# A change to a kernel

A Trainium2 kernel in raw Bass. Each change is traced through the code before it is run; then its result is given, and at the end why.

## The inputs

From the reference program:

~~~python
D_MODEL = 1024
BATCH = 1
SEQ = 256
DEPTH = 2
MIX_WIDTH = 2 * D_MODEL
RET_WIDTH = MIX_WIDTH // 4
SSD_WIDTH = MIX_WIDTH // 2
FOX_WIDTH = MIX_WIDTH // 4
RET_HEAD_DIM = 128
RET_HEADS = RET_WIDTH // RET_HEAD_DIM
SSD_HEAD_DIM = 64
SSD_HEADS = SSD_WIDTH // SSD_HEAD_DIM
SSD_GROUPS = 2
SSD_STATE = 128
CONV_K = 4
CONV_DIM = SSD_WIDTH + 2 * SSD_GROUPS * SSD_STATE
FOX_HEAD_DIM = 64
FOX_HEADS = FOX_WIDTH // FOX_HEAD_DIM
CHUNK = 128
Q_BLOCK = 128
ROPE_BASE = 10000.0
EPS = 1e-6
IN_SIZES = (RET_WIDTH, RET_WIDTH, RET_WIDTH, RET_WIDTH,
            CONV_DIM, SSD_HEADS, SSD_WIDTH,
            FOX_WIDTH, FOX_WIDTH, FOX_WIDTH, FOX_WIDTH,
            FOX_HEADS)
N_IN = sum(IN_SIZES)
IN_OFFSETS = tuple(int(v) for v in np.cumsum(IN_SIZES)[:-1])
GRID_W = 64
CTX_LEN = 256
CONV_DIM_2 = 512
CONV_K_2 = 31
MLSTM_HEADS = 4
MLSTM_DIM = 1024
MLSTM_HEAD_DIM = MLSTM_DIM // MLSTM_HEADS
MLSTM_CHUNK = 64
M_INIT = -1e30
ATTN_HEADS = 8
ATTN_KV_HEADS = 2
def setup_inputs(seed=0):
    out = dict(first_inputs(seed))
    for name, value in second_inputs(seed + 1).items():
        if name != "x":
            out[name + "_2"] = value
    return out
def setup_inputs(seed=0):
    import zlib
    import numpy as np
    out = dict(_drawn_inputs(seed))
    spreads = {}
    factors = {'norm_g': 5.324,
     'conv_b': 6.723,
     'd_skip': 9.439,
     'ssd_norm_g': 8.0,
     'b_forget': 3.666,
     'norm1_w_2': 7.552,
     'norm2_w_2': 6.51,
     'branch_gate_b_2': 8.0,
     'conv_dw_b_2': 8.0,
     'conv_ln_w_2': 8.0,
     'conv_ln_b_2': 8.0,
     'mlstm_norm_w_2': 8.0,
     'q_norm_w_2': 8.0,
     'k_norm_w_2': 8.0,
     'ffn_conv_b_2': 7.051}
    for name, (base, spread) in spreads.items():
        noise = np.random.default_rng([zlib.crc32(name.encode()), seed]).standard_normal(out[name].shape)
        drawn = base * np.exp(spread * noise) if base else spread * noise
        out[name] = jnp.asarray(drawn.astype(out[name].dtype))
    for name, factor in factors.items():
        out[name] = (out[name] * factor).astype(out[name].dtype)
    return out
~~~

## The kernel

This version passes the check below. Parts that the changes do not touch are left out, as marked.

~~~python
from contextlib import ExitStack
import numpy as np
import concourse.bass as bass
from concourse import mybir
F32 = mybir.dt.float32
F32R = mybir.dt.float32r
I32 = mybir.dt.int32
ALU = mybir.AluOpType
ACT = mybir.ActivationFunctionType
AX_X = mybir.AxisListType.X
P = 128
D = 1024
KT = D // P
SEQ = 256
CTX = 256
DEPTH = 2
# ... lines 17 to 26 left out
CONV_K, CONV_T = 4, 12
# ... lines 28 to 37 left out
D_FF = 2816
# ... lines 39 to 55 stand in the diff
CONST1 = {"ret": (0, RET_HEADS * CAUSAL), "mask": (RET_HEADS * CAUSAL, CAUSAL), "fox": ((RET_HEADS + 1) * CAUSAL, CAUSAL)}
N_CONST1 = (RET_HEADS + 2) * CAUSAL
def shape_constants():
    c = np.zeros((P, N_CONST), np.float32)
    def put(name, a):
        c[:, CONST[name][0]:CONST[name][0] + CONST[name][1]] = a
# ... lines 62 to 66 left out
    for name, half in (("rota", 64), ("rotb", 32)):
# ... lines 68 to 80 left out
    t = np.arange(SEQ)
    ang = np.concatenate([(t // 64)[:, None].astype(f) * inv, (t % 64)[:, None].astype(f) * inv], 1)
    put("axc", np.cos(ang).astype(f).T[p % 32])
# ... lines 84 to 89 stand in the diff
        g = np.log(1.0 - 2.0 ** (-5.0 - h))
        w = np.where(lag >= 0, np.exp(g * np.maximum(lag, 0)), 0.0)
        d[:, h * CAUSAL:(h + 1) * CAUSAL] = np.concatenate([w, w[:, :P]], 1)
    low = (p[:, None] <= p[None, :])
# ... lines 94 to 98 left out
for _l in range(DEPTH):
# ... lines 100 to 103 left out
    PARAM_ROWS[f"p2b_{_l}"] = [("conv_dw_w_2", 124)]
# ... lines 105 to 141 stand in the diff
    def whole(name, a, l, c0, r0=0, nk=KT, n=256):
        return name, [(nk, 0, n, rows(a, l, r0, nk, c0, n))]
    for l in range(DEPTH):
        for s in range(2):
            yield whole(("rv", l, s), w["w_in"], l, RV + s * 256)
        yield ("dtf", l), [(KT, 0, 16, rows(w["w_in"], l, 0, KT, DTO, 16)), (KT, 16, 8, rows(w["w_in"], l, 0, KT, FO, 8))]
        for part, off, n in (("fv", FV, 2), ("rq", RQ, 2), ("rk", RK, 2), ("xbc", XBC, 6), ("fq", FQ, 2), ("fk", FK, 2)):
            for s in range(n):
                yield whole((part, l, s), w["w_in"], l, off + s * 256)
        for part, s in SSD_GATES:
            yield whole((part, l, s), w["w_in"], l, {"z": ZO, "rg": RG, "fg": FG}[part] + s * 256)
        for half in range(2):
            for s in range(4):
                yield whole(("wo", 1, l, s, half), w["w_out"], l, s * 256, half * D)
    for l in range(DEPTH):
        yield whole(("akv", l, 0), w["w_in_2"], l, AK)
        for s in range(2):
            yield whole(("cug", l, s), w["w_in_2"], l, CU + 512 + s * 256)
            yield whole(("cua", l, s), w["w_in_2"], l, CU + s * 256)
        yield whole(("mg", l), w["w_in_2"], l, MG, n=16)
        for part, off, n in (("mk", MK, 4), ("aq", AQ, 2), ("mq", MQ, 4), ("mv", MV, 4)):
            for s in range(n):
                yield whole((part, l, s), w["w_in_2"], l, off + s * 256)
        for s in range(4):
            yield whole(("mo", l, s), w["w_in_2"], l, MO + s * 256)
        gates, outs = [], []
        for b, (name, nk) in enumerate((("w_conv_out_2", 4), ("w_attn_out_2", 4), ("w_mlstm_out_2", 8))):
            gate = (0, 2, 1)[b]
            for s in range(4):
                gates.append(whole(("bg", l, b, s), w["w_in_2"], l, BG + gate * D + s * 256))
                outs.append(whole(("bo", l, b, s), w[name], l, s * 256, nk=nk))
        yield from gates[:3]
        for n in range(12):
            yield from (gates[n + 1:n + 2] if n > 1 else []) + [outs[n]]
        for s in range(4):
            yield whole(("wo", 2, l, s, 0), w["w_out_2"], l, s * 256)
        for s in range(11):
            yield whole(("upa", l, s), w["ffn_w_up_2"], l, s * 256)
            yield whole(("upg", l, s), w["ffn_w_up_2"], l, D_FF + s * 256)
        for s in range(4):
            for part, nk in enumerate((8, 8, 6)):
                yield whole(("down", l, s, part), w["ffn_w_down_2"], l, s * 256, part * D, nk)
SPLIT_BUFS = 3
GATES_WHOLE = 3
def split_part(name):
# ... lines 187 to 199 left out
        return "down", name[1]
# ... lines 201 to 208 stand in the diff
        self.n, self.seen = 0, {}
    def step(self, *names):
        self.n += 1
        for name in names:
            self.found[name] = (self.key, self.n)
        return self.sems[self.key], 1
    def wait_ge(self, sem, value):
        if self.seen.get(id(sem), 0) < value:
            self.eng.wait_ge(sem, value)
            self.seen[id(sem)] = value
def program(nc, w, out, known):
    found = {}
    units = {}
    ctx = ExitStack()
# ... lines 223 to 230 stand in the diff
            with ExitStack() as inner:
                if at:
                    inner.enter_context(nc.sbuf_tensor(f"ahead_{len(laid)}_{at}", [P, at], F32))
# ... lines 234 to 240 left out
        ring_low = under([P, RING, KT * 256])
        ring = sb("ring", [P, RING, KT * 256])
# ... lines 243 to 251 stand in the diff
        gain2 = sb("gain2", [P, DEPTH, 2, KT, 2])
        dskip = sb("dskip", [P, DEPTH, KT])
# ... lines 254 to 286 left out
        def const(name):
            at, n = CONST[name]
            return cst[:, at:at + n]
        def col(group, name):
            at = 0
            for x, n in PARAM_ROWS[group]:
                if x == name:
                    return cols[:, GROUPS.index(group), at:at + n]
                at += n
            raise KeyError(name)
# ... lines 297 to 302 stand in the diff
        q1, k1 = A(RET_HEADS, SEQ), A(RET_HEADS, SEQ)
# ... lines 304 to 329 left out
        R = Carve(xs_at)
        rot_a, rot_b = R(2, 512), R(2, 512)
# ... lines 332 to 337 left out
        S = Carve(xpad_at)
# ... lines 339 to 345 stand in the diff
        glup = B(DW_T, 2, SEQ + DW_K - 1)
        assert B.at == CACC_AT
# ... lines 348 to 401 left out
        slots = list(weight_slots(w))
# ... lines 403 to 417 left out
        def half_low(n):
# ... lines 419 to 429 stand in the diff
            if known is None:
                return sems["pe"], 0
            key, value = known[name]
            return sems[key], value
        @block.sync
        def _(sync):
            sp = Steps(sync, None, sems, found)
            counts = {}
            def load(key, dst, src, *names):
                sync.dma_start(dst, src, allow_slow_non_contiguous=key == "small").then_inc(sems[key], 16)
                counts[key] = counts.get(key, 0) + 16
                for name in names:
                    found[name] = (key, counts[key])
            def load_slot(n):
                name, parts = slots[n]
                if n >= RING:
                    sp.wait_ge(*when(("used", slots[n - RING][0])))
                for nk, c0, nn, src in parts:
                    load(f"ring{n % RING}", slot_view(name)[:, 0:nk, c0:c0 + nn], src, ("slot", name))
            def load_rows(g, group):
# ... lines 450 to 452 left out
                for name, n in PARAM_ROWS[group]:
                    name, _, part = name.partition(":")
# ... lines 455 to 470 left out
                    load(key, prow[at:at + n, g, :], src)
                    at += n
# ... lines 473 to 486 stand in the diff
                load("small", fbias[:, l:l + 1], w["b_forget"][l].rearrange("(h o) -> h o", o=1))
                load("small", mgb[:, l, :], w["mlstm_gate_b_2"][l].rearrange("(g h) -> h g", h=4))
# ... lines 489 to 492 left out
            for n in range(RING, len(slots)):
                if slots[n][0] == ("akv", 0, 0):
                    sp.wait_ge(*when(("used", ("wo", 1, DEPTH - 1, 3, 0))))
# ... lines 496 to 501 left out
# ... lines 502 to 512 stand in the diff
                    pe.wait_ge(*when(("read", bank_owner[b])))
                bank_owner[b] = name
# ... lines 515 to 522 stand in the diff
                return tensor.matmul(o, a, b, start=first, stop=last)
            def strip(o, wt, j, rhs, nk=KT, first=True, last=True, k0=0):
# ... lines 525 to 527 left out
            def split_strip(o, name, j, lo, low=h_low, k0=0, first=True, last=True, end=TT, high=None, parts=None):
# ... lines 529 to 531 left out
                parts = parts or phase
# ... lines 533 to 535 left out
                for k in range(nk):
                    pe.wait_ge(*when(("h_high",) + parts + (k0 + k,)))
# ... lines 538 to 541 left out
                for k in range(nk):
# ... lines 543 to 562 stand in the diff
                u = unit(("rows", g))
# ... lines 564 to 578 stand in the diff
                    pe.wait_ge(*when(("sq1", l, t)))
# ... lines 580 to 588 stand in the diff
                    u = unit(name)
                    for j in range(2):
                        i = split_strip(u[:, j * SEQ:(j + 1) * SEQ], name, j, 0, one_low, end=SEQ)
                        i.then_inc(*pe.step(("used_half", half_no[name, j]), *([("used", name), ("full", name)] if j else [])))
# ... lines 593 to 595 left out
                def project_tok(part, n):
                    for s in range(n):
                        wt = take((part, l, s))
# ... lines 599 to 605 left out
                wt = take(("dtf", l))
# ... lines 607 to 706 left out
                    tensor.transpose(u[:, SEQ:CAUSAL], s[:, SEQ:CAUSAL], ident).then_inc(*pe.step(("full", ("foxt", l, h))))
# ... lines 708 to 716 left out
                for i2 in range(2):
                    u = unit(("retq", l, i2))
                    pe.wait_ge(*when(("retsq", l, i2)))
# ... lines 720 to 725 stand in the diff
                    i = mm(u[:, 0:SEQ], ones, xconv[:, t, :], t == 0, t == KT - 1)
                i.then_inc(*pe.step(("full", ("ssdq", l))))
                def project_out(s, half, j):
# ... lines 729 to 734 left out
                    i.then_inc(*pe.step(("used_half", half_no[name, j]), *([("full", ("wo1", l, s, half)), ("used", name)] if j else [])))
# ... lines 736 to 754 left out
            for t in range(KT):
                u = unit(("ctx", t))
                for b in range(2):
# ... lines 758 to 764 stand in the diff
# ... lines 765 to 770 left out
                wt = take(("akv", l, 0))
# ... lines 772 to 792 left out
                def project_values(n):
                    s, b2, b = n // 4, n // 2 % 2, n % 2
                    wt = take(("mv", l, s)) if n % 4 == 0 else slot_view(("mv", l, s))
# ... lines 796 to 878 left out
                def project_mo(t):
                    wt = take(("mo", l, t // 2)) if t % 2 == 0 else slot_view(("mo", l, t // 2))
# ... lines 881 to 913 left out
                def m_values(hd, d):
                    if d == 0:
                        order = [(0, [(lo, TT)]), (1, [(max(lo, P), TT)]), (2, [(2 * P, TT)]), (3, [(3 * P, TT)])]
                    elif lo == 0:
                        order = [(1, [(0, TT)]), (0, [(0, P), (CTX, TT)]), (3, [(CTX, TT)]), (2, [(CTX, 3 * P)])]
                    else:
                        order = [(1, [(CTX, TT)]), (0, [(CTX, TT)]), (3, [(CTX, TT)]), (2, [(CTX, 3 * P)])]
# ... lines 921 to 949 left out
                def branch_gate(n):
# ... lines 951 to 954 left out
                    wt = take(("bg", l, b, s))
# ... lines 956 to 973 left out
                for b, (high, low, parts) in enumerate(((None, None, None), (att_tiles, att_low, ("att", l)), (mh_tiles, mh_low, ("mh", l)))):
                    for s in range(4):
# ... lines 976 to 981 left out
                        wt = take(name)
# ... lines 983 to 1000 left out
                for s in range(11):
                    for part in ("upa", "upg"):
# ... lines 1003 to 1005 left out
                        wt = take((part, l, s))
# ... lines 1007 to 1012 left out
                for s in range(4):
                    us = [unit(("down", l, 2 * s + j)) for j in range(2)]
                    for part, nk in enumerate((8, 8, 6)):
                        wt = take(("down", l, s, part))
# ... lines 1017 to 1040 left out
        def bank(name):
            return ps[:, units[name], :]
        def full(name):
            return ("full", name)
        def read(name):
            return ("read", name)
        @block.scalar
        def _(scalar):
            a = Steps(scalar, "act", sems, found)
            def rms_root(unit_name, o, n, name, lo=0, hi=None):
# ... lines 1051 to 1057 stand in the diff
                    split_next[0] += 1
                    a.wait_ge(*when(("slot", split_halves[m][0])))
                    if m >= SPLIT_BUFS:
                        a.wait_ge(*when(("used_half", m - SPLIT_BUFS)))
                    scalar.activation(half_high(m), half_raw(m), ACT.Copy).then_inc(*a.step(("w_high", m)))
# ... lines 1063 to 1072 stand in the diff
                    a.wait_ge(*when(("xn1", l, t)))
                    scalar.activation(h1[:, t, :], h1[:, t, :], ACT.Identity, scale=gain1[:, l, t:t + 1], bias=mod1[:, l, t:t + 1]).then_inc(*a.step(("h1", l, t)))
# ... lines 1075 to 1078 left out
                for s in range(2):
                    a.wait_ge(*when(full(("rv", l, s))))
# ... lines 1081 to 1100 left out
                for s in range(2):
                    high_parts(one, half_no[("rq", l, 0), s])
                    a.wait_ge(*when(full(("fv", l, s))))
                    scalar.activation(fv[:, :, s * 256:(s + 1) * 256], bank(("fv", l, s)).rearrange("p (a b) -> p a b", a=2), ACT.Copy).then_inc(*a.step(("fv", l, s), read(("fv", l, s))))
                for part, dst, scale in (("rq", q1, 1.0), ("rk", k1, RET_DH ** -0.5)):
                    for s in range(2):
# ... lines 1107 to 1111 left out
                        scalar.activation(dst[:, 2 * s:2 * s + 2, :].rearrange("p a b -> p (a b)"), bank((part, l, s)), ACT.Copy, scale=scale).then_inc(*a.step(("raw" + part[1], l, s), read((part, l, s))))
# ... lines 1113 to 1118 stand in the diff
                        a.wait_ge(*when(("foxpT", l - 1, FOX_HEADS - 1)))
                        a.wait_ge(*when(("pads", l)))
# ... lines 1121 to 1130 stand in the diff
                    a.wait_ge(*when(("conv", l, t)))
                    scalar.activation(xconv[:, t, :], xconv[:, t, :], ACT.Silu, bias=col(g1, "conv_b")[:, t:t + 1]).then_inc(*a.step(("xconv", l, t)))
                for b in range(2):
                    for half in range(2):
                        a.wait_ge(*when(full(("xst", l, b, half))))
                        a.wait_ge(*when(("roped", l, "k", 1)))
                        scalar.activation(xs_tok[:, b, half * 512:(half + 1) * 512], bank(("xst", l, b, half)), ACT.Copy).then_inc(*a.step(("xst", l, b, half), read(("xst", l, b, half))))
                for i2 in range(2):
                    a.wait_ge(*when(("reto", l, i2)))
                    scalar.activation(k1[:, 2 * i2:2 * i2 + 2, :], q1[:, 2 * i2:2 * i2 + 2, :], ACT.Square).then_inc(*a.step(("retsq", l, i2)))
# ... lines 1141 to 1146 stand in the diff
# ... lines 1147 to 1159 left out
                for t in range(KT):
                    a.wait_ge(*when(("u", l, t)))
# ... lines 1162 to 1167 stand in the diff
                    for t in range(t0, t1):
                        a.wait_ge(*when(("mixed", l, t)))
                        scalar.activation(mixed_high[t // KT][:, t % KT, :], mixed[:, t, :], ACT.Copy).then_inc(*a.step(("h_high", "wo1", l, t)))
# ... lines 1171 to 1193 left out
            def second_layer(l):
# ... lines 1195 to 1222 left out
                mix = ("mix", l)
# ... lines 1224 to 1334 left out
                def branch_gate(n):
                    b, t = n // KT, n % KT
                    gate = (0, 2, 1)[b]
                    if n // 2 >= GATES_WHOLE - 1:
                        first = half_no[("bg", l, GATES_WHOLE // 4, GATES_WHOLE % 4), 0]
# ... lines 1340 to 1368 left out
                for s in range(11):
                    for part, name in enumerate(("upa", "upg")):
                        for j in range(2):
# ... lines 1372 to 1379 left out
                            scalar.activation(o, bank((name, l, t))[:, lo:TT].rearrange("p (a b) -> p a b", b=SEQ), ACT.Copy).then_inc(*a.step(("upad", l, s, part, j), read((name, l, t))))
# ... lines 1381 to 1384 left out
            for l in range(DEPTH):
                second_layer(l)
# ... lines 1387 to 1393 stand in the diff
                        p.wait_ge(*when(("w_high", n)))
                        gpsimd.tensor_tensor(half_low(n), half_raw(n), half_high(n).bitcast(F32), ALU.subtract).then_inc(*p.step(("w_low", n)))
            def whole_again(l):
# ... lines 1397 to 1434 stand in the diff
            low_parts(("wo2", 1))
            low_parts(("up", 1))
            low_parts(("down", 1))
# ... lines 1438 to 1476 stand in the diff
                    v.wait_ge(*when("ang"))
                    vector.tensor_scalar(turn, ang, 1.0 / (2 * np.pi), off / (2 * np.pi), ALU.mult, ALU.add).then_inc(*v.step(("turn", off)))
                    v.wait_ge(*when(("turn", off)))
                    vector.tensor_scalar(turn, turn, ROUND, -ROUND, ALU.add, ALU.add).then_inc(*v.step(("turns", off)))
                    v.wait_ge(*when(("turns", off)))
                    vector.scalar_tensor_tensor(out=rem, in0=turn, scalar=-TWO_PI_A, in1=ang, op0=ALU.mult, op1=ALU.add).then_inc(*v.step(("rem1", off)))
                    v.wait_ge(*when(("rem1", off)))
                    vector.scalar_tensor_tensor(out=rem, in0=turn, scalar=-TWO_PI_B, in1=rem, op0=ALU.mult, op1=ALU.add).then_inc(*v.step(("rem2", off)))
                    v.wait_ge(*when(("rem2", off)))
                    vector.scalar_tensor_tensor(out=rem, in0=turn, scalar=-TWO_PI_C, in1=rem, op0=ALU.mult, op1=ALU.add).then_inc(*v.step(("rem3", off)))
                    v.wait_ge(*when(("rem3", off)))
# ... lines 1488 to 1506 stand in the diff
                vector.reciprocal(rms1, rms1).then_inc(*v.step(("rms1", l)))
                v.wait_ge(*when(("rms1", l)))
# ... lines 1509 to 1516 stand in the diff
# ... lines 1517 to 1581 left out
                def conv(t):
# ... lines 1583 to 1585 left out
                    for k in range(CONV_K):
                        wk = col(g1, "conv_w")[:, k * CONV_T + t:k * CONV_T + t + 1]
                        x = xpad[:, t, k:k + SEQ]
                        last = (("conv", l, t),) if k == CONV_K - 1 else ()
# ... lines 1590 to 1690 left out
                def mixed_fox(t):
                    fox_out(t)
                    high = mixed_high[1][:, 4 + t, :]
                    v.wait_ge(*when(("used", ("fg", l, 1))))
# ... lines 1695 to 1697 left out
                def weights_low_out(n):
                    n += half_no[("wo", 1, l, 0, 0), 0]
                    v.wait_ge(*when(("w_high", n)))
# ... lines 1701 to 1706 stand in the diff
                            v.wait_ge(*when(("x1", l, t, 0)))
                        names = [("x1", l, t, half)] + ([("x1", l, t)] if half else []) + ([read(("wo1", l, s, half))] if j else [])
                        vector.scalar_tensor_tensor(out=xT[:, t, :], in0=bank(("wo1", l, s, half))[:, j * SEQ:(j + 1) * SEQ], scalar=mod1[:, l, 16 + t:17 + t], in1=xT[:, t, :], op0=ALU.mult, op1=ALU.add).then_inc(*v.step(*names))
# ... lines 1710 to 1727 left out
# ... lines 1728 to 1733 stand in the diff
# ... lines 1734 to 1764 left out
            for t in range(KT):
                vector.scalar_tensor_tensor(out=xT[:, t, :], in0=xT[:, t, :], scalar=col("p0", "final_g")[:, t:t + 1], in1=rms1, op0=ALU.mult, op1=ALU.mult).then_inc(*v.step(("xfin", t)))
            def second_layer(l):
                lo = 0 if l < DEPTH - 1 else CTX
# ... lines 1769 to 1776 stand in the diff
                        out=gain2[:, l, i2, :, 0:n], in0=mod2[:, l, i2 * 24 + 8:i2 * 24 + 16, 0:n], scalar=1.0,
                        in1=col(g2, name).rearrange("p (a b) -> p a b", b=1).to_broadcast([P, KT, n]), op0=ALU.add,
# ... lines 1779 to 1807 left out
                first = 1 if lo else 0
# ... lines 1809 to 1856 left out
                axc, axs = const("axc"), const("axs")
# ... lines 1858 to 1931 left out
                            vector.tensor_tensor(x, x, const("low" if d == 0 else "up"), ALU.mult).then_inc(*v.step(("mp", l, hd, d, s)))
# ... lines 1933 to 2148 left out
    for _ in range(2):
# ... lines 2150 to 2154 left out
~~~

## The check

Each version is built for the chip and then run in the instruction-level simulator with its race detector on. The run must end, and the outputs must be finite and agree with the reference within bounds. A version can fail by a data race, a semaphore race, a deadlock, NaN or inf, wrong values, a read of memory that it has not written, or a refusal by the build. The simulator fills memory that was never written with NaN and refuses most reads of bytes that still belong to an earlier tile. The race detector takes semaphore waits and drains, with what follows from them, as order. Queue order serves between TensorE's matmuls and transposes, except in the row-tile case below; on another engine it does not order a compute instruction's write after an earlier compute instruction's read, whatever the distance. It also counts as data races, when nothing orders them, two engines on one PSUM bank and 32-partition quadrant, reads included; two matmuls from different row tiles of one tiling mode into one bank and quadrant; and two Pool instructions in which different Q7 cores both read or both write the same 16 partitions, the cores being counted from each operand's start partition. A wait on an engine's compute instruction covers its earlier compute instructions. Most reads of SBUF or PSUM bytes last written under another tensor's name are refused, padding included.

## Change 1, to the kernel above

~~~diff
--- before.py
+++ after.py
@@ -39,17 +39,12 @@
 FT = D_FF // P
 FFN_K = 3
 SSD_GATES = (("z", 0), ("rg", 0), ("z", 1), ("rg", 1), ("z", 2), ("fg", 0), ("z", 3), ("fg", 1))
-ADA_LAG = 4
-ADA_BUFS = 4
-LONG_SLOTS = {("z",): 2, ("rg",): 2, ("fg",): 2, ("wo", 0): 3, ("wo", 1): 1}
-ADA_SHIFT = 1
-ADA_EARLY = 9
 CU, MQ, MK, MV, MO, MG = 0, 1024, 2048, 3072, 4096, 5120
 AQ, AK, AV, BG = 5136, 5648, 5776, 5904
 CONST = {}
 _at = 0
 for _name, _n in [("ident", P), ("ones", P), ("blk", P), ("rota", P), ("rotb", P), ("dup0", P), ("dup1", P),
-                  ("low", P), ("up", P), ("axc", SEQ), ("axs", SEQ), ("freq", 1), ("eps", 1)]:
+                  ("low", P), ("up", P), ("axc", SEQ), ("axs", SEQ), ("freq", 1), ("eps", 1), ("pick", 3)]:
     CONST[_name] = (_at, _n)
     _at += _n
 N_CONST = _at
@@ -84,6 +79,7 @@
     put("axs", np.sin(ang).astype(f).T[p % 32])
     put("freq", (f(10000.0) ** (-(p % 64).astype(f) / f(64))).astype(f)[:, None])
     put("eps", EPS)
+    put("pick", (p[:, None] % 32 == np.arange(3)[None, :]))
     d = np.zeros((P, N_CONST1), np.float32)
     lag = np.arange(SEQ)[None, :] - p[:, None]
     for h in range(RET_HEADS):
@@ -105,37 +101,32 @@
     PARAM_ROWS[f"p2c_{_l}"] = [("ffn_conv_w_2:0", 88)]
     PARAM_ROWS[f"p2d_{_l}"] = [("ffn_conv_w_2:1", 44), ("ffn_conv_b_2", 44)]
 GROUPS = list(PARAM_ROWS)
-def spread_conditioning(names):
-    behind, taken_before = {}, {}
-    second = [(2, 0, s) for s in range(24)]
-    for blk, l, nxt in ((1, 0, [(1, 1, s) for s in range(12)] + second[:ADA_EARLY]), (1, 1, second[ADA_EARLY:]),
-                        (2, 0, [(2, 1, s) for s in range(24)])):
-        order = layer_slots(names, blk, l)
-        long = [1] * ADA_SHIFT + [LONG_SLOTS.get((name[0], *name[4:5]), 1) for name in order[:-ADA_LAG - 1 - ADA_SHIFT]]
-        vectors = [vectors_of(*slot) for slot in nxt]
-        for n, slot in enumerate(nxt):
-            at = next(i for i in range(len(long)) if sum(long[:i + 1]) * sum(vectors) > sum(vectors[:n]) * sum(long))
-            behind.setdefault(order[at], []).append(slot)
-            taken_before.setdefault(order[at + ADA_LAG], []).append(slot)
-    return behind, taken_before
-def layer_slots(names, blk, l):
-    a, b = names.index(("rv", 1, 0)), names.index(("akv", 0, 0))
-    c, d = names.index(("bg", 0, 0, 0)), names.index(("akv", 1, 0))
-    return {(1, 0): names[:a], (1, 1): names[a:b], (2, 0): names[c:d]}[(blk, l)]
-def vectors_of(blk, l, s):
-    return 2 if blk == 2 and (l < DEPTH - 1 or s < 8) else 1
+ADA_FIRST = 4
+def conditioning_pairs():
+    order = [(1, 0, i) for i in range(6)] + [(1, 1, i) for i in range(6)]
+    order += [(2, l, i) for l in range(DEPTH) for i in range(12)]
+    hosts = []
+    for l in range(DEPTH):
+        hosts += [("xbc", l, s) for s in range(1, 6)] + [(part, l, s) for part in ("fq", "fk") for s in range(2)]
+        hosts += [(part, l, s) for part, s in SSD_GATES[:7]]
+    assert len(order) == ADA_FIRST + len(hosts)
+    return order, {host: ADA_FIRST + n for n, host in enumerate(hosts)}
+def pair_slots(pair):
+    blk, l, i = pair
+    return [("ada", blk, l, 2 * i + s) for s in range(2)]
 def weight_slots(w):
     def conditioning(blk, l, s):
         a = w["w_ada"] if blk == 1 else w["ada_w_2"]
         return ("ada", blk, l, s), [(KT, 0, 256, a[l, :, s * 256:(s + 1) * 256].rearrange("(k p) n -> p k n", p=P))]
-    main = list(main_slots(w))
-    behind, _ = spread_conditioning([name for name, _ in main])
-    for s in range(12):
-        yield conditioning(1, 0, s)
-    for name, parts in main:
+    order, hosted = conditioning_pairs()
+    for pair in order[:ADA_FIRST]:
+        for slot in pair_slots(pair):
+            yield conditioning(*slot[1:])
+    for name, parts in main_slots(w):
+        if name in hosted:
+            for slot in pair_slots(order[hosted[name]]):
+                yield conditioning(*slot[1:])
         yield name, parts
-        for slot in behind.get(name, ()):
-            yield conditioning(*slot)
 def main_slots(w):
     def rows(a, l, r0, nk, c0, n):
         return a[l, r0:r0 + nk * P, c0:c0 + n].rearrange("(k p) n -> p k n", p=P)
@@ -201,8 +192,6 @@
     if name[0] in ("upa", "upg") and name != ("upa", name[1], 0):
         return "up", name[1]
     return None
-def on_gpsimd(s):
-    return s % 3 == 2
 class Steps:
     def __init__(self, eng, key, sems, found):
         self.eng, self.key, self.sems, self.found = eng, key, sems, found
@@ -223,8 +212,7 @@
     with ctx:
         def sb(name, shape, dt=F32):
             return ctx.enter_context(nc.sbuf_tensor(name, shape, dt))
-        RING = 4
-        ADA_BANK = 7
+        RING = 5
         ps = ctx.enter_context(nc.psum_tensor("ps", [P, 8, 512], F32))
         xcT = sb("xcT", [P, KT, TT])
         def under(shape, at=0):
@@ -243,9 +231,8 @@
         w_high = sb("w_high", [P, SPLIT_BUFS, KT, P], F32R)
         cst = sb("cst", [P, N_CONST])
         cols = sb("cols", [P, len(GROUPS), P])
-        csil = sb("csil", [P, 24])
-        ada_acc = sb("ada_acc", [P, ADA_BUFS, 2, 256])
-        ada_part = sb("ada_part", [P, KT // 2, 256])
+        csel = sb("csel", [P, KT, 32])
+        ada_y = sb("ada_y", [P, 2, 512])
         mod1 = sb("mod1", [P, DEPTH, 24])
         gain1 = sb("gain1", [P, DEPTH, KT])
         mod2 = sb("mod2", [P, DEPTH, 48, 2])
@@ -297,6 +284,7 @@
         ident, ones = const("ident"), const("ones")
         eps = const("eps")
         one_col = ones[:, 0:1]
+        pick = const("pick")
         A = Carve()
         b1c = A(N_CONST1)
         cosT, sinT = A(SEQ), A(SEQ)
@@ -339,7 +327,7 @@
         prow = S(len(GROUPS), P)
         x_tok = S(2, D)
         S.at = max(S.at, xs_at)
-        posi = sb("posi", [P, SEQ], I32)
+        posi = rot_b[:, 0, 0:SEQ].bitcast(I32)
         posf, ang, turn, rem = (rot_a[:, 0, 0:SEQ], rot_a[:, 0, SEQ:], rot_a[:, 1, 0:SEQ], rot_a[:, 1, SEQ:])
         B = Carve()
         glup_at = B.at
@@ -419,11 +407,7 @@
             (name, j), (nk, columns) = split_halves[n], half_size(n)
             place = ring_low[:, slot_of[name] % RING, :].rearrange("p (k n) -> p k n", k=KT)
             return place[:, 0:nk, j * P:j * P + columns]
-        ada_slots = [name[1:] for name, _ in slots if name[0] == "ada"]
-        ada_order = {slot: n for n, slot in enumerate(ada_slots)}
-        def modulation(blk):
-            at, tiles = (0, 48) if blk == 2 else (96, 24)
-            return ps[:, ADA_BANK, at:at + 2 * tiles].rearrange("p (t e) -> p t e", e=2)
+        ada_pairs, ada_hosts = conditioning_pairs()
         def slot_view(name):
             return ring[:, slot_of[name] % RING, :].rearrange("p (k n) -> p k n", k=KT)
         def when(name):
@@ -473,14 +457,16 @@
             load_rows(0, GROUPS[0])
             found["c_rows"] = ("c_rows", counts["c_rows"])
             load("consts", cst[:, :], w["shape_consts"], "cst")
-            for n in range(RING):
+            load_slot(0)
+            load_slot(1)
+            load("x_in", x_tok, w["x"][0].rearrange("(b p) f -> p b f", p=P), "x_in")
+            for n in range(2, RING):
                 load_slot(n)
-            load("x_in", x_tok, w["x"][0].rearrange("(b p) f -> p b f", p=P), "x_in")
             for g, group in enumerate(GROUPS[1:]):
                 load_rows(g + 1, group)
             found["rows"] = ("rows", counts["rows"])
             load("small", b1c, w["shape_consts_1"])
-            load("small", posi[:, :], w["positions"][0:1, :].to_broadcast([P, SEQ]))
+            load("small", posi, w["positions"][0:1, :].to_broadcast([P, SEQ]))
             for l in range(DEPTH):
                 load("small", dtb[:, l:l + 1], w["dt_bias"][l].rearrange("(h o) -> h o", o=1))
                 load("small", nega[:, l:l + 1], w["a_log"][l].rearrange("(h o) -> h o", o=1))
@@ -502,11 +488,8 @@
         def _(tensor):
             pe = Steps(tensor, "pe", sems, found)
             bank_owner = [None] * 8
-            _, taken_before = spread_conditioning([name for name, _ in slots if name[0] != "ada"])
             turn_of = [0]
             def unit(name):
-                if turn_of[0] % 8 == ADA_BANK and bank_owner[ADA_BANK] == "mods":
-                    turn_of[0] += 1
                 b = turn_of[0] % 8
                 turn_of[0] += 1
                 if bank_owner[b] is not None:
@@ -515,8 +498,10 @@
                 units[name] = b
                 return ps[:, b, :]
             def take(name):
-                for slot in taken_before.get(name, ()):
-                    ada(*slot)
+                if name in ada_hosts:
+                    ada(ada_hosts[name])
+                    if ada_hosts[name] > ADA_FIRST:
+                        ada_sum(ada_hosts[name] - 1)
                 pe.wait_ge(*when(("slot", name)))
                 return slot_view(name)
             def mm(o, a, b, first=True, last=True):
@@ -543,20 +528,22 @@
                     pe.wait_ge(*when(("h_low",) + parts + (k0 + k,)))
                     i = mm(o, half_high(n)[:, k, :], low[:, k0 + k, lo:end], False, last and k == nk - 1)
                 return i
-            def ada(blk, l, s):
-                if (blk, l, s) in ((1, 0, 0), (1, 1, 0), (2, 1, 0)) and bank_owner[ADA_BANK] is not None:
-                    pe.wait_ge(*when(("read", bank_owner[ADA_BANK])))
-                if (blk, l, s) == (2, 0, ADA_EARLY):
-                    pe.wait_ge(*when(("read", ("mods", 1, 1))))
-                bank_owner[ADA_BANK] = "mods"
-                units[("mods", blk, l)] = ADA_BANK
-                u = modulation(blk)
-                acc = ada_acc[:, ada_order[blk, l, s] % ADA_BUFS]
-                for e in range(vectors_of(blk, l, s)):
-                    pe.wait_ge(*when(("ada_acc", blk, l, s, e)))
-                    for j in range(2):
-                        i = mm(u[:, 2 * s + j, e:e + 1], acc[:, e, j * P:(j + 1) * P], one_col)
-                i.then_inc(*pe.step(("full", ("ada", blk, l, s)), ("full", ("mods", blk, l))))
+            def ada(n):
+                u = unit(("ada_y", n))
+                for half, slot in enumerate(pair_slots(ada_pairs[n])):
+                    pe.wait_ge(*when(("slot", slot)))
+                    wt = slot_view(slot)
+                    for turn in range(2):
+                        for g in range(4):
+                            k = 4 * turn + g
+                            i = mm(u[g * 32:(g + 1) * 32, half * 256:(half + 1) * 256], csel[:, k, :], wt[:, k, :], turn == 0, turn == 1)
+                    i.then_inc(*pe.step(("used", slot), *([("full", ("ada_y", n))] if half else [])))
+            def ada_sum(n):
+                u = unit(("ada_m", n))
+                pe.wait_ge(*when(("ada_y", n)))
+                for t in range(4):
+                    i = mm(u[:, 3 * t:3 * t + 3], ada_y[:, n % 2, t * P:(t + 1) * P], pick)
+                i.then_inc(*pe.step(("full", ("ada_m", n))))
             pe.wait_ge(*when("cst"))
             def turn_rows(g):
                 n = sum(r for _, r in PARAM_ROWS[GROUPS[g]])
@@ -564,15 +551,21 @@
                 tensor.transpose(u[:, 0:n], prow[0:n, g, :], ident[0:n, 0:n]).then_inc(*pe.step(("full", ("rows", g))))
             pe.wait_ge(*when("c_rows"))
             turn_rows(0)
+            pe.wait_ge(*when("csel"))
+            ada(0)
             pe.wait_ge(*when("x_in"))
             for t in range(KT):
                 u = unit(("x", t))
                 for b in range(2):
                     i = tensor.transpose(u[:, b * P:(b + 1) * P], x_tok[:, b, t * P:(t + 1) * P], ident)
                 i.then_inc(*pe.step(("full", ("x", t))))
+            ada(1)
+            ada_sum(0)
             pe.wait_ge(*when("rows"))
             for g in range(1, len(GROUPS)):
                 turn_rows(g)
+            ada(2)
+            ada_sum(1)
             def first_layer(l):
                 u = unit(("ssq1", l))
                 for t in range(KT):
@@ -580,9 +573,9 @@
                     i = mm(u[:, 0:SEQ], ones, (xconv if l else h1)[:, t, :], t == 0, t == KT - 1)
                 i.then_inc(*pe.step(("full", ("ssq1", l))))
                 if l == 0:
-                    for s in range(12):
-                        ada(1, 0, s)
-                    bank_owner[ADA_BANK] = ("mods", 1, l)
+                    ada(3)
+                    ada_sum(2)
+                    ada_sum(3)
                 def project_slot(part, s):
                     name = (part, l, s)
                     take(name)
@@ -720,6 +713,8 @@
                     mm(u, ones, k1[:, 2 * i2:2 * i2 + 2, :]).then_inc(*pe.step(("full", ("retq", l, i2))))
                 fox_scores(1)
                 project_slot("fg", 1)
+                if l == DEPTH - 1:
+                    ada_sum(len(ada_pairs) - 1)
                 u = unit(("ssdq", l))
                 for t in range(KT):
                     pe.wait_ge(*when(("usq", l, t)))
@@ -758,7 +753,6 @@
                     i = tensor.transpose(u[:, b * P:(b + 1) * P], ctx_tok[:, b, t * P:(t + 1) * P], ident)
                 i.then_inc(*pe.step(("full", ("ctx", t))))
             def second_layer(l):
-                bank_owner[ADA_BANK] = ("mods", 2, l)
                 lo = 0 if l < DEPTH - 1 else CTX
                 width = TT - lo
                 def norm(i2, lo):
@@ -1051,7 +1045,25 @@
                 a.wait_ge(*when(full(unit_name)))
                 scalar.activation(o, bank(unit_name)[:, lo:hi], ACT.Sqrt, scale=1.0 / n, bias=eps).then_inc(*a.step(name, read(unit_name)))
             a.wait_ge(*when(("cols", 0)))
-            scalar.activation(csil[:, :], cols[:, 0, 0:24], ACT.Silu).then_inc(*a.step("csil"))
+            a.wait_ge(*when("csel_zero"))
+            for vector in range(3):
+                scalar.activation(csel[:, :, vector], cols[:, 0, vector * KT:(vector + 1) * KT], ACT.Silu).then_inc(*a.step("csel"))
+            def ada_out(n):
+                a.wait_ge(*when(full(("ada_y", n))))
+                scalar.activation(ada_y[:, n % 2, :], bank(("ada_y", n)), ACT.Copy).then_inc(*a.step(("ada_y", n), read(("ada_y", n))))
+            def mod_out(n):
+                blk, l, i = ada_pairs[n]
+                a.wait_ge(*when(full(("ada_m", n))))
+                u = bank(("ada_m", n))[:, 0:12].rearrange("p (t e) -> p t e", e=3)
+                if blk == 1:
+                    scalar.activation(mod1[:, l, 4 * i:4 * i + 4], u[:, :, 0], ACT.Copy).then_inc(*a.step(("mod_raw", n), read(("ada_m", n))))
+                else:
+                    scalar.activation(mod2[:, l, 4 * i:4 * i + 4, :], u[:, :, 1:3], ACT.Copy).then_inc(*a.step(("mod_raw", n), read(("ada_m", n))))
+            def conditioning(host):
+                if host in ada_hosts:
+                    ada_out(ada_hosts[host])
+                    if ada_hosts[host] > ADA_FIRST:
+                        mod_out(ada_hosts[host] - 1)
             def high_parts(phase, n):
                 while split_next[0] <= min(n, last_half[phase]):
                     m = split_next[0]
@@ -1063,10 +1075,21 @@
             split_next = [0]
             def first_layer(l):
                 g1 = f"p1_{l}"
+                if l == 0:
+                    ada_out(0)
+                    ada_out(1)
+                    mod_out(0)
                 for t in range(KT):
                     a.wait_ge(*when(("x1", l - 1, t) if l else ("xT", t)))
                     scalar.activation((xconv if l else h1)[:, t, :], xT[:, t, :], ACT.Square).then_inc(*a.step(("sq1", l, t)))
+                if l == 0:
+                    ada_out(2)
+                    mod_out(1)
                 rms_root(("ssq1", l), rms1, D, ("root1", l), 0, SEQ)
+                if l == 0:
+                    ada_out(3)
+                    mod_out(2)
+                    mod_out(3)
                 one = ("one", l)
                 a.wait_ge(*when(("gain1", l)))
                 for t in range(KT):
@@ -1113,6 +1136,7 @@
                 a.wait_ge(*when("zeros"))
                 for s in range(6):
                     high_parts(one, half_no[("xbc", l, s), 1] + 2)
+                    conditioning(("xbc", l, s))
                     a.wait_ge(*when(full(("xbc", l, s))))
                     if l:
                         a.wait_ge(*when(("foxv", l - 1, FOX_HEADS - 1)))
@@ -1121,10 +1145,12 @@
                     scalar.activation(xpad[:, 2 * s:2 * s + 2, CONV_K - 1:], bank(("xbc", l, s)).rearrange("p (a b) -> p a b", a=2), ACT.Copy).then_inc(*a.step(("xpad", l, s), read(("xbc", l, s))))
                 for s in range(2):
                     high_parts(one, half_no[("fq", l, s), 1] + 2)
+                    conditioning(("fq", l, s))
                     a.wait_ge(*when(full(("fq", l, s))))
                     scalar.activation(fqT[:, 2 * s:2 * s + 2, :], bank(("fq", l, s)).rearrange("p (a b) -> p a b", a=2), ACT.Copy, scale=FOX_DH ** -0.5).then_inc(*a.step(("fq", l, s), read(("fq", l, s))))
                 for s in range(2):
                     high_parts(one, half_no[("fk", l, s), 1] + 2)
+                    conditioning(("fk", l, s))
                     a.wait_ge(*when(full(("fk", l, s))))
                     scalar.activation(fkT[:, 2 * s:2 * s + 2, :], bank(("fk", l, s)).rearrange("p (a b) -> p a b", a=2), ACT.Copy).then_inc(*a.step(("fk", l, s), read(("fk", l, s))))
                 for t in range(CONV_T):
@@ -1141,6 +1167,7 @@
                 def gate(part, s):
                     dst = {"z": zs, "rg": rgs, "fg": fgs}[part]
                     high_parts(one, half_no[(part, l, s), 1] + 2)
+                    conditioning((part, l, s))
                     a.wait_ge(*when(full((part, l, s))))
                     scalar.activation(dst[:, 2 * s:2 * s + 2, :].rearrange("p a b -> p (a b)"), bank((part, l, s)), ACT.Silu).then_inc(*a.step((part, l, s), read((part, l, s))))
                 for h in range(SSD_HEADS):
@@ -1162,6 +1189,8 @@
                     a.wait_ge(*when(("xconv_used", l, t)))
                     scalar.activation(xconv[:, t, :], mixed[:, 4 + t, :], ACT.Square).then_inc(*a.step(("usq", l, t)))
                 gate("fg", 1)
+                if l == DEPTH - 1:
+                    mod_out(len(ada_pairs) - 1)
                 mixing = ("wo1", l)
                 def mixed_highs(t0, t1):
                     a.wait_ge(*when(("used", ("fg", l, 1))))
@@ -1387,7 +1416,7 @@
         @block.gpsimd
         def _(gpsimd):
             p = Steps(gpsimd, "pool", sems, found)
-            p.wait_ge(*when("csil"))
+            gpsimd.memset(csel[:, :, :], 0.0).then_inc(*p.step("csel_zero"))
             def low_parts(phase):
                 for n, (name, _) in enumerate(split_halves):
                     if split_part(name) == phase:
@@ -1397,38 +1426,8 @@
                 p.wait_ge(*when(full(("mq", l, KT - 1))))
                 for t in range(KT):
                     gpsimd.tensor_tensor(hT[:, t, :], h_low[:, t, :].bitcast(F32), h_high["mix"][:, t, :].bitcast(F32), ALU.add).then_inc(*p.step(("h_back", l, t)))
-            for slot in ada_slots:
-                blk, l, s = slot
-                if slot == (2, 1, 0):
-                    low_parts(("mix", 0))
-                    whole_again(0)
-                if (blk, l) == (1, 0) and not on_gpsimd(s):
-                    continue
-                wt = slot_view(("ada",) + slot)
-                n = ada_order[slot]
-                nv = vectors_of(blk, l, s)
-                p.wait_ge(*when(("slot", ("ada",) + slot)))
-                if n >= ADA_BUFS:
-                    p.wait_ge(*when(full(("ada",) + ada_slots[n - ADA_BUFS])))
-                for e in range(nv):
-                    first = (0 if blk == 1 else 8) + 8 * e
-                    c = csil[:, first:first + KT].rearrange("p (k o) -> p k o", o=1).to_broadcast([P, KT, 256])
-                    name = ("ada_part", blk, l, s, e)
-                    acc = ada_acc[:, n % ADA_BUFS, e, :]
-                    for part in range(2):
-                        used = [("used", ("ada",) + slot)] if (part, e) == (1, nv - 1) else []
-                        gpsimd.tensor_tensor(ada_part[:, :, :], wt[:, 4 * part:4 * part + 4], c[:, 4 * part:4 * part + 4], ALU.mult).then_inc(*p.step(name + (part, 4), *used))
-                        p.wait_ge(*when(name + (part, 4)))
-                        gpsimd.tensor_tensor(ada_part[:, 0:2], ada_part[:, 0:2], ada_part[:, 2:4], ALU.add).then_inc(*p.step(name + (part, 2)))
-                        p.wait_ge(*when(name + (part, 2)))
-                        if part == 0:
-                            gpsimd.tensor_tensor(acc, ada_part[:, 0], ada_part[:, 1], ALU.add).then_inc(*p.step(name + (0, 1)))
-                            p.wait_ge(*when(name + (0, 1)))
-                        else:
-                            gpsimd.tensor_tensor(ada_part[:, 0], ada_part[:, 0], ada_part[:, 1], ALU.add).then_inc(*p.step(name + (1, 1)))
-                            p.wait_ge(*when(name + (1, 1)))
-                            gpsimd.tensor_tensor(acc, acc, ada_part[:, 0], ALU.add).then_inc(*p.step(("ada_acc",) + slot + (e,)))
-                            p.wait_ge(*when(("ada_acc",) + slot + (e,)))
+            low_parts(("mix", 0))
+            whole_again(0)
             low_parts(("mix", 1))
             whole_again(1)
             low_parts(("gate", 1))
@@ -1438,39 +1437,20 @@
         @block.vector
         def _(vector):
             v = Steps(vector, "dve", sems, found)
-            def ada_sums(s):
-                v.wait_ge(*when(("slot", ("ada", 1, 0, s))))
-                wt = slot_view(("ada", 1, 0, s))
-                if s >= ADA_BUFS:
-                    v.wait_ge(*when(full(("ada", 1, 0, s - ADA_BUFS))))
-                o = ada_acc[:, s % ADA_BUFS, 0, :]
-                vector.tensor_scalar(o, wt[:, 0, :], csil[:, 0:1], None, ALU.mult, ALU.bypass).then_inc(*v.step(("ada_sum", s, 0)))
-                for k in range(1, KT):
-                    v.wait_ge(*when(("ada_sum", s, k - 1)))
-                    last = (("ada_acc", 1, 0, s, 0), ("used", ("ada", 1, 0, s))) if k == KT - 1 else ()
-                    vector.scalar_tensor_tensor(out=o, in0=wt[:, k, :], scalar=csil[:, k:k + 1], in1=o, op0=ALU.mult, op1=ALU.add).then_inc(
-                        *v.step(("ada_sum", s, k), *last))
             def parameters(g):
                 n = sum(r for _, r in PARAM_ROWS[GROUPS[g]])
                 v.wait_ge(*when(full(("rows", g))))
                 vector.tensor_copy(cols[:, g, 0:n], bank(("rows", g))[:, 0:n]).then_inc(*v.step(("cols", g), read(("rows", g))))
             parameters(0)
-            v.wait_ge(*when("csil"))
-            for s in range(ADA_BUFS):
-                if not on_gpsimd(s):
-                    ada_sums(s)
             for t in range(KT):
                 v.wait_ge(*when(full(("x", t))))
                 vector.tensor_copy(xT[:, t, :], bank(("x", t))[:, 0:SEQ]).then_inc(*v.step(("xT", t), read(("x", t))))
             for g in range(1, len(GROUPS)):
                 parameters(g)
-            for s in range(ADA_BUFS, 12):
-                if not on_gpsimd(s):
-                    ada_sums(s)
             def angles():
                 v.wait_ge(*when("small"))
                 v.wait_ge(*when("cst"))
-                vector.tensor_copy(posf, posi[:, :]).then_inc(*v.step("posf"))
+                vector.tensor_copy(posf, posi).then_inc(*v.step("posf"))
                 v.wait_ge(*when("posf"))
                 vector.tensor_scalar(ang, posf, const("freq"), None, ALU.mult, ALU.bypass).then_inc(*v.step("ang"))
                 for o, off in ((sinT, 0.0), (cosT, HALF_PI)):
@@ -1488,19 +1468,15 @@
                     vector.tensor_scalar(rem, rem, off, PI_INSIDE, ALU.add, ALU.min).then_inc(*v.step(("rem4", off)))
                     v.wait_ge(*when(("rem4", off)))
                     vector.tensor_scalar(o, rem, -PI_INSIDE, None, ALU.max, ALU.bypass).then_inc(*v.step(("angle", off), "angles"))
-            def ada_mod(blk, l):
-                v.wait_ge(*when(full(("mods", blk, l))))
-                if (blk, l) == (1, 1):
-                    v.wait_ge(*when(full(("ada", 2, 0, ADA_EARLY - 1))))
-                u = modulation(blk)
+            def ada_mod(blk, l, t0, t1):
+                v.wait_ge(*when(("mod_raw", ada_pairs.index((blk, l, t1 // 4 - 1)))))
                 if blk == 1:
-                    vector.tensor_tensor(mod1[:, l, :], u[:, 0:24, 0], col(f"p1_{l}", "b_ada"), ALU.add).then_inc(
-                        *v.step(("mod", blk, l), read(("mods", blk, l))))
+                    m = mod1[:, l, t0:t1]
+                    vector.tensor_tensor(m, m, col(f"p1_{l}", "b_ada")[:, t0:t1], ALU.add).then_inc(*v.step(("mod", blk, l, t1)))
                 else:
-                    b = col(f"p2a_{l}", "ada_b_2").rearrange("p (a b) -> p a b", b=1)
-                    for t0, t1, nv in ((0, 48, 2),) if l < DEPTH - 1 else ((0, 16, 2), (16, 48, 1)):
-                        vector.tensor_tensor(mod2[:, l, t0:t1, 0:nv], u[:, t0:t1, 0:nv], b[:, t0:t1].to_broadcast([P, t1 - t0, nv]), ALU.add).then_inc(
-                            *v.step(("mod", blk, l), read(("mods", blk, l))))
+                    m = mod2[:, l, t0:t1, :]
+                    b = col(f"p2a_{l}", "ada_b_2")[:, t0:t1].rearrange("p (a b) -> p a b", b=1)
+                    vector.tensor_tensor(m, m, b.to_broadcast([P, t1 - t0, 2]), ALU.add).then_inc(*v.step(("mod", blk, l, t1)))
             def first_layer(l):
                 g1 = f"p1_{l}"
                 v.wait_ge(*when(("root1", l)))
@@ -1509,8 +1485,8 @@
                 v.wait_ge(*when(full(("ssq1", l))))
                 for t in range(KT):
                     vector.tensor_tensor(h1[:, t, :], xT[:, t, :], rms1, ALU.mult).then_inc(*v.step(("xn1", l, t)))
-                ada_mod(1, l)
-                v.wait_ge(*when(("mod", 1, l)))
+                ada_mod(1, l, 0, 24 if l else 16)
+                v.wait_ge(*when(("mod", 1, l, 24 if l else 16)))
                 vector.scalar_tensor_tensor(out=gain1[:, l, :], in0=mod1[:, l, 8:16], scalar=1.0, in1=col(g1, "norm_g"), op0=ALU.add,
                                             op1=ALU.mult).then_inc(*v.step(("gain1", l)))
                 def weights_low(part, s, halves=(0, 1)):
@@ -1701,6 +1677,7 @@
                     vector.tensor_tensor(half_low(n), half_raw(n), half_high(n).bitcast(F32), ALU.subtract).then_inc(*v.step(("w_low", n)))
                 def add_out(s, half):
                     v.wait_ge(*when(full(("wo1", l, s, half))))
+                    v.wait_ge(*when(("mod", 1, l, 24)))
                     for j in range(2):
                         t = 2 * s + j
                         if half:
@@ -1728,6 +1705,8 @@
                 for t in range(KT):
                     vector.scalar_tensor_tensor(out=mixed[:, 4 + t, :], in0=mixed[:, 4 + t, :], scalar=col(g1, "ssd_norm_g")[:, t:t + 1], in1=rms1, op0=ALU.mult, op1=ALU.mult).then_inc(*v.step(("mixed", l, 4 + t)))
                 weights_low_out(0)
+                if l == 0:
+                    ada_mod(1, 0, 16, 24)
                 mixed_lows(4, KT)
                 for h in range(FOX_HEADS):
                     if h:
@@ -1769,8 +1748,8 @@
                 width = TT - lo
                 streams = [(CTX, 0)] if lo else [(CTX, 0), (0, 1)]
                 g2 = f"p2a_{l}"
-                ada_mod(2, l)
-                v.wait_ge(*when(("mod", 2, l)))
+                ada_mod(2, l, 0, 48)
+                v.wait_ge(*when(("mod", 2, l, 48)))
                 for i2, name in enumerate(("norm1_w_2", "norm2_w_2")):
                     n = 2 if i2 == 0 else len(streams)
                     vector.scalar_tensor_tensor(
~~~

### Trace

1. Hunks in order.
 - Constants: the ADA_* set goes; `pick` (3 columns) is added to `CONST` and `put`.
 - Slots: conditioning is yielded as pairs, 4 up front and 32 before named hosts.
 - Memory: `RING` 4→5; `csil`, `ada_acc`, `ada_part` and `posi` go; `csel` [P,8,32] and `ada_y` [P,2,512] come; `posi` becomes a view of `rot_b`.
 - Sync: `x_in` loads after slot 1.
 - TensorE: bank 7 is no longer reserved; new `ada(n)` and `ada_sum(n)`, called from `take` and the prologue.
 - ScalarE: fills `csel`, adds `ada_out` and `mod_out`.
 - Pool: one memset; the conditioning sums go.
 - VectorE: `ada_sums` goes; `ada_mod` adds the bias in place, in ranges.

2. Space. Removed bytes per partition: 96 + 8192 + 4096 + 1024 = 13408. Added: 8192 (ring) + 1024 (`csel`) + 4096 (`ada_y`) + 12 (`pick`) = 13324. The total falls by 84 bytes.

3. Counting pairs. `order` holds 6 + 6 + 2·12 = 36. Hosts per layer are 5 xbc, 4 fq/fk and 7 gates, 16; 4 + 32 = 36, so the assert holds. A pair is 512 columns, four tiles: 6 pairs give the 24 tiles of `mod1`, 12 give the 48 of `mod2`.

4. Arithmetic of `ada`. `mm(u[g * 32:(g + 1) * 32, ...], csel[:, k, :], wt[:, k, :], turn == 0, turn == 1)`, k = 4·turn + g: K=128, M=32, N=256. Does a first matmul clear another open group? The Trainium skill's PSUM page gives the zero region as the bank times the quadrants written. Each g owns one quadrant, and half 0 closes both turns before half 1 starts, so no open group is cleared. All four use the full rows, so they are one row tile in different column tiles. Start partition 96 is among the 0/32/64/96 that the TensorE page allows. Row 32g+v then holds the part of vector v from k = g and g+4.

5. Arithmetic of `ada_sum`. The stationary operand is `ada_y[:, n % 2, t * P:(t + 1) * P]`, the moving one `pick`, 1 where p % 32 == e. The output [128,3] sums rows e, 32+e, 64+e, 96+e: the full product. `mod_out` views 12 columns as (t,e), takes e=0 for block 1 and 1:3 for block 2. The old `csil` offsets 0, 8 and 16 match vectors 0, 1 and 2. Values agree.

6. Is all of `csel` written? The Pool memset steps `csel_zero`; ScalarE waits for that and for `("cols", 0)`, then writes columns 0..2; TensorE waits `"csel"`, which names the last of the three steps. Rows v = 3..31 come from zeros, so `ada_y` is finite. `pick` is in `cst`, and `pe.wait_ge(*when("cst"))` precedes.

7. `ada_y` has two buffers. Could `ada_out(6)` overwrite buffer 0 while `ada_sum(4)` reads it? `take(host 5)` issues ada(5), ada_sum(4); host 6 issues ada(6), ada_sum(5). `ada_out(6)` waits `full(("ada_y", 6))`, later than ada_sum(4), and that wait covers it. In the prologue the order is ada 0, 1, sum 0, ada 2, sum 1, ada 3, sum 2, sum 3; ada_out(2) follows sum 0 and ada_out(3) follows sum 1. The last, sum 35, follows z3's ada_out(35). Closed.

8. Prologue banks: rows0→0, ada_y0→1, x0..x5→2..7, x6→0, x7→1 (needs ada_y0 read), ada_y1→2, ada_m0→3, then the row groups from bank 4. ScalarE reads ada_y0, ada_y1 and ada_m0 before its first square, none depending on a later TensorE instruction. TensorE's sum 1 waits ada_y1. ssq1 waits the squares, which wait only `xT`. ada_out(2) comes after the squares, and sum 2 after ssq1. ada_out(3) needs ada(3), issued before sums 2 and 3. No cycle.

9. Ring order. Slots 0..4 load at once; slot 5 waits for slot 0's use, by ada(0). ada(2) uses slots 4 and 5, ada(3) 6 and 7. Middle trip: with xbc0 at n, its successors are pair n+1, n+2, xbc1 n+3, pair n+4, n+5, xbc2 n+6. ScalarE at s=1 looks ahead to xbc2, whose load waits used(n+1), signalled by ada(4). Half 5 waits used_half 2, that is xbc1's half 0. TensorE reaches it through ada(4) with no sum. At s=2, TensorE does ada(5) then sum 4, which needs ada_y4, copied by ScalarE at s=1 after its lookahead. With five slots the lookahead always reaches back to the host's first pair slot.

10. Does `ada_sum(n-1)` delay TensorE on something ScalarE issues too late? The host's own halves need `w_high` from the previous host's `high_parts` (for `("xbc", l, 1)`, from that of `("xbc", l, 0)`, which is no host); `conditioning` stands directly after that call. Its `full` waits name matmuls TensorE issues before the previous host's strips. The new dependency is at nearly the same point as the old one. Two extra units per host shorten the bank rotation, which now has 8 banks; the units in the fox and retention parts are left out, so that margin cannot be counted. `ada_y` and `ada_m` themselves are read before their host's bank.

11. VectorE. `ada_mod(1, 0, 0, 16)` waits pair 3, `(1, 0, 16, 24)` pair 5 (mod_out at xbc3), `(1, 1, 0, 24)` pair 11 (mod_out at fk1 of layer 0), and `(2, l, 0, 48)` pairs 23 and 35. All are issued in the first block before use. `add_out` waits `("mod", 1, l, 24)`, VectorE's own step: is it issued earlier? In layer 0 it stands before `mixed_lows(4, KT)`, which half 0 of `wo1` needs. No self-wait.

12. Removed `ada_sums` waits: what now orders VectorE's reads of `cols` and `xT` behind its own writes? `v.wait_ge(*when(("rms1", l)))` waits on a VectorE step later than `parameters` and the copies, and covers them. ScalarE reads follow the `gain1` wait. `gain1` and `mod` have waits between them.

13. `posi` in `rot_b`: the DMA writes it under that tensor, and `"small"` is waited before `tensor_copy(posf, posi)`. The copy's own step is waited, `v.wait_ge(*when("posf"))`, before the angle chain, which the rotations need; so later writes of `rot_b` follow the read. Could `x_tok` reach it? `rot_b` starts 4096 bytes past `xs_at`; the carve sizes between are left out. The bitcast keeps 4-byte elements, so it is legal.

14. Pool: `low_parts(("mix", 0))` now starts at once, but each item waits `w_high`, which follows the slot load on ScalarE. `whole_again(0)` keeps its own `full(("mq", ...))` wait. No removed wait carried either one.

15. Weighing: no fault appears in the printed lines. The riskiest new access is the two-buffer `ada_y`, closed by `full(("ada_y", n))` lying behind `ada_sum(n-2)` in TensorE order. Residual doubts are the unseen bank rotation and the `rot_b` overlap. The forecast is a pass.

Verdict before the run: it passes the check (chance of passing: 81 in 100).

### Result

The version passed the check. It also gave the right result on a Trainium2 chip.

## Why change 1 passed

A near version deadlocked:

~~~text
DeadlockException: Deadlock detected!
simulate(): machine quiescent with 74 timeline(s) still parked — deadlock:
  core 0 I-137: parked on SemWait { wait: SyncWait { sync_type: semaphore, id: 100, ant_name: Some("pe_steps"), wait_mode: sem_ge_imm, wait_value: Some(33), wait_reg: None }, receive_overhead_ns: 0 }
  core 0 I-14371: parked on SemWait { wait: SyncWait { sync_type: semaphore, id: 100, ant_name: Some("pe_steps"), wait_mode: sem_ge_imm, wait_value: Some(54), wait_reg: None }, receive_overhead_ns: 8 }
[cut]
~~~

From that version to this one:

~~~diff
--- before.py
+++ after.py
@@ -501,5 +501,6 @@
                 if name in ada_hosts:
                     ada(ada_hosts[name])
-                    ada_sum(ada_hosts[name] - 1)
+                    if ada_hosts[name] > ADA_FIRST:
+                        ada_sum(ada_hosts[name] - 1)
                 pe.wait_ge(*when(("slot", name)))
                 return slot_view(name)
@@ -1062,5 +1063,6 @@
                 if host in ada_hosts:
                     ada_out(ada_hosts[host])
-                    mod_out(ada_hosts[host] - 1)
+                    if ada_hosts[host] > ADA_FIRST:
+                        mod_out(ada_hosts[host] - 1)
             def high_parts(phase, n):
                 while split_next[0] <= min(n, last_half[phase]):
~~~

Each pair must be summed once, and the guard `if ada_hosts[name] > ADA_FIRST:` keeps that true. Pairs 0 to 3 have no host. Their sums run in the prologue, which ends with `ada_sum(3)` on TensorE and `mod_out(3)` on ScalarE. The first host, `("xbc", 0, 1)`, carries pair 4, and 4 > 4 is false, so pair 3 is not summed again there.

The near version lacks the guard in both `take` and `conditioning`, and so repeats pair 3. The code decides what follows: `self.found[name] = (self.key, self.n)` keeps only the last step under a name, and `when` reads that from `known`. The prologue's `mod_out(3)` then waits for the second `("full", ("ada_m", 3))`, inside the take of `("xbc", 0, 1)`. TensorE cannot get there: its projections need `h1`, or `h_high` made from `h1`, and ScalarE scales and shifts `h1` only after that `mod_out(3)`. This is a cycle.

The message fits: waits on `pe_steps` stay parked, at 33 and 54. The later one, 54, is likely this wait; the message names neither engine nor partner. With the guard, each `ada_m` name has one step, and pairs 4 to 34 are summed in the next host's `take`, pair 35 by its own call. A semaphore cycle of this kind would hang a chip too; that was not run.

The trace in hindsight. The forecast was right. Step 9 came nearest to the deciding place, saying that TensorE reaches xbc1 "through ada(4) with no sum", and step 8 found the prologue free of a cycle. Neither says why a second sum of pair 3 would hang: a repeated name overwrites its recorded step.

Step 9 is false in "With five slots the lookahead always reaches back to the host's first pair slot": at z3, slot m, fg1 is slot m+1 and waits for m-4, while z3's pair is m-2 and m-1. Step 10 is false in "Two extra units per host": the host of pair 4 takes one. Step 12 is false in "ScalarE reads follow the `gain1` wait": the squares read `xT` before it, behind `("xT", t)`, and the writes of `csel` read `cols` behind `("cols", 0)`.

Steps 10 and 13 left bank rotation and the `rot_b` overlap to unprinted lines; the pass settles both for the simulator.

To carry over. Where waits are looked up by name and the last step under a name wins, check, when work is moved from a prologue into hosts, that the first host does not repeat the prologue's last item.
